# A change to a kernel

A Trainium2 kernel in Tile for eight cores. Each change is traced through the code before it is run; then its result is given, and at the end why.

## The inputs

From the reference program:

~~~python
D_MODEL = 1024
BATCH = 1
SEQ = 512
DEPTH = 1
CHUNK = 64
N_META = 16
HEAD_DIM = 64
D_MIX = D_MODEL
A_HEADS = 8
A_KV_HEADS = 2
A_GROUP = A_HEADS // A_KV_HEADS
WINDOW = 128
WINDOW_CHUNKS = WINDOW // CHUNK
B_HEADS = 8
SB_BLOCK = 128
D_FF = 2816
EPS = 1e-6
A_Q = A_HEADS * HEAD_DIM
A_KV = A_KV_HEADS * HEAD_DIM
B_W = B_HEADS * HEAD_DIM
D_IN = A_Q + 2 * A_KV + 3 * B_W
kernel_name = "hymba_swa_sink_stickbreaking_macaron"
_drawn_inputs = setup_float32
def setup_float32(seed: int = 0) -> dict:
    key = jax.random.key(0)
    ks = jax.random.split(key, 20)
    f32 = jnp.float32
    def w(k, shape, fan_in):
        return jax.random.normal(k, shape, f32) * (fan_in ** -0.5)
    def gain(k, shape):
        return 1.0 + 0.05 * jax.random.normal(k, shape, f32)
    return {
        "x": jax.random.normal(ks[0], (BATCH, SEQ, D_MODEL), f32),
        "meta_tokens": jax.random.normal(ks[1], (N_META, D_MODEL), f32),
        "ffn1_norm_g": gain(ks[2], (DEPTH, D_MODEL)),
        "ffn1_w_gate": w(ks[3], (DEPTH, D_MODEL, D_FF), D_MODEL),
        "ffn1_w_up": w(ks[4], (DEPTH, D_MODEL, D_FF), D_MODEL),
        "ffn1_w_down": w(ks[5], (DEPTH, D_FF, D_MODEL), D_FF),
        "mix_norm_g": gain(ks[6], (DEPTH, D_MODEL)),
        "w_in": w(ks[7], (DEPTH, D_MODEL, D_IN), D_MODEL),
        "q_norm_g": gain(ks[8], (DEPTH, HEAD_DIM)),
        "k_norm_g": gain(ks[9], (DEPTH, HEAD_DIM)),
        "sinks": 0.5 * jax.random.normal(ks[10], (DEPTH, A_HEADS), f32),
        "attn_out_g": gain(ks[11], (DEPTH, A_Q)),
        "sb_out_g": gain(ks[12], (DEPTH, B_W)),
        "w_o": w(ks[13], (DEPTH, D_MIX, D_MODEL), D_MIX),
        "ffn2_norm_g": gain(ks[14], (DEPTH, D_MODEL)),
        "ffn2_w_gate": w(ks[15], (DEPTH, D_MODEL, D_FF), D_MODEL),
        "ffn2_w_up": w(ks[16], (DEPTH, D_MODEL, D_FF), D_MODEL),
        "ffn2_w_down": w(ks[17], (DEPTH, D_FF, D_MODEL), D_FF),
    }
def setup_float32(seed=0):
    import zlib
    import numpy as np
    out = dict(_drawn_inputs(seed))
    spreads = {}
    factors = {'q_norm_g': 2.834, 'ffn2_norm_g': 3.951, 'sinks': 5.575}
    for name, (base, spread) in spreads.items():
        noise = np.random.default_rng([zlib.crc32(name.encode()), seed]).standard_normal(out[name].shape)
        drawn = base * np.exp(spread * noise) if base else spread * noise
        out[name] = __import__('jax').numpy.asarray(drawn.astype(out[name].dtype))
    for name, factor in factors.items():
        out[name] = (out[name] * factor).astype(out[name].dtype)
    return out
def setup_inputs():
    return {k: jnp.asarray(v).astype(jnp.bfloat16) for k, v in setup_float32(0).items()}
~~~

## The kernel

This version passes the check below. Parts that the changes do not touch are left out, as marked.

~~~python
import heapq
import ml_dtypes
import numpy as np
import concourse.bass as bass
from concourse import mybir
G = [list(range(8))]
BF = mybir.dt.bfloat16
F32 = mybir.dt.float32
AF = mybir.ActivationFunctionType
OP = mybir.AluOpType
ET = mybir.EngineType
AX = mybir.AxisListType
ALL = ("core_a", "core_b", "hbm")
EPS = 1e-6
NEG = -1e30
ZMAX = 40.0
def input_shard_spec():
    return {
        "ffn1_w_gate": (None, None, ALL),
        "ffn1_w_up": (None, None, ALL),
        "ffn1_w_down": (None, ALL, None),
        "ffn2_w_gate": (None, None, ALL),
        "ffn2_w_up": (None, None, ALL),
        "ffn2_w_down": (None, ALL, None),
        "w_o": (None, None, ALL),
        "mix_norm_g": (None, ALL),
        "sinks": (None, ALL),
    }
def _alibi_table():
    q = np.arange(128)[:, None]
    c = np.arange(128)[None, :]
    t = np.zeros((128, 320), np.float32)
    for j in range(4):
        t[:, 16 * j : 16 * j + 16] = 16 + 128 * j + q - np.arange(16)[None, :]
    t[:, 64:192] = np.where((q < 64) & (c >= 64), (q + 128) - c, 1e30)
    t[:, 192:320] = np.where((q >= 64) | (c < 64), np.abs(q - c), 1e30)
    return t
def kernel(tc, ins, outs):
    nc = tc.nc
    out = outs[0]
    NTOK = (272, 256)
# ... lines 42 to 58 left out
    with (
        tc.sbuf_pool(name="sb", bufs=1) as sb,
        tc.sbuf_pool(name="wk", bufs=2) as wk,
        tc.psum_pool(name="ps", bufs=1) as ps,
    ):
        def S(shape, dt, name):
            return sb.tile(shape, dt, name=name)
        def MM(name="mm"):
            return ps.tile([128, 512], F32, name=name, tag="mm", bufs=5)
        def ST(name="st"):
            return ps.tile([128, 512], F32, name=name, tag="st", bufs=1)
        def TR(name="tr"):
            return ps.tile([128, 1024], BF, name=name, tag="tr", bufs=1)
        mm = nc.tensor.matmul
        x_sb = S([128, 4, 1024], BF, "x_sb")
        meta = S([16, 1024], BF, "meta")
        x = ins["x"][0].rearrange("(t p) d -> p t d", p=128)
        w1g, w1u = S([128, 8, 352], BF, "w1g"), S([128, 8, 352], BF, "w1u")
        w2g, w2u = S([128, 8, 352], BF, "w2g"), S([128, 8, 352], BF, "w2u")
        w1d, w2d = S([128, 3, 1024], BF, "w1d"), S([128, 3, 1024], BF, "w2d")
        w_in = S([128, 8, 6, 64], BF, "w_in")
        w_o = S([128, 8, 128], BF, "w_o")
        vec1 = S([8, 128], BF, "vec1")
        vec = S([64, 128], BF, "vec")
        I = S([128, 128], BF, "I")[:]
        cst = S([128, 451], BF, "cst")
        ali = S([128, 320], F32, "ali")
        slope = S([128, 1], F32, "slope")
        sink = S([128, 1], BF, "sink")
        x_own = S([128, 4, 128], BF, "x_own")
        meta_own = S([16, 128], BF, "meta_own")
        maskT, tri, ones = cst[:, 0:128], cst[:, 128:256], cst[:, 256:384]
        recv = [S([128, 8, NTOK[h]], BF, f"recv{h}") for h in range(2)]
        hg = [S([128, 8, NTOK[h]], BF, f"hg{h}") for h in range(2)]
        ss1 = [S([128, 8, 3 - h], F32, f"ss1_{h}") for h in range(2)]
        att = [S([128, 8, 256], BF, f"att{h}") for h in range(2)]
        ssa = [S([128, 8, 4], F32, f"ssa_{h}") for h in range(2)]
        h2a = [S([128, 8, 256], BF, f"h2a{h}") for h in range(2)]
# ... lines 97 to 108 left out
        gqk = S([128, 1], F32, "gqk")
        xn = [S([128, 8, NTOK[h]], BF, f"xn{h}") for h in range(2)]
        act1 = [S([128, 3, NTOK[h]], BF, f"act1_{h}") for h in range(2)]
        h1T = [S([128, 256], F32, f"h1T{h}") for h in range(2)]
        qT = [S([128, 256], BF, f"qT{h}") for h in range(2)]
        kT = [S([128, NTOK[h]], BF, f"kT{h}") for h in range(2)]
        vm = S([16, 128], BF, "vm")
        vt = [S([128, 128], BF, f"vt{j}") for j in range(4)]
        act2 = [[S([128, 3, 128], BF, f"act2_{h}{t}") for t in range(2)] for h in range(2)]
        MT = [(0, 128), (128, 128), (256, 96)]
        with tc.collective(replica_groups=G, shared_outs=[t[:] for t in shared], sems=24) as cc:
            sem_i = iter(cc.sems)
            def send(dst, src, **kw):
                s = next(sem_i)
                if not isinstance(dst, bass.AP):
                    dst = dst[:]
                inc = cc.remote_dma_broadcast_einops(dst, src, remote_sem=s, **kw)
                cc.wait_inc(s, inc, acquire=[dst])
            def rs_act(dst, src, w):
                t = wk.tile([128, w], F32, name=f"lnr{w}")
                nc.scalar.activation(t[:], src, AF.Ln)
                nc.scalar.activation(dst, t[:], AF.Exp, scale=-0.5)
            def rs_pool(dst, src, w):
                nc.gpsimd.tensor_tensor(dst, src, mhalf[:].broadcast_to([128, w]), OP.pow)
            D = nc.sync.dma_start
            D(out=x_sb[:, 0, :], in_=x[:, 0, :])
            D(out=I, in_=d_id[:])
            D(out=vec1[:], in_=ins["ffn1_norm_g"][0].rearrange("(k p) -> k p", p=128))
            D(out=x_sb[:, 1, :], in_=x[:, 1, :])
            D(out=meta[:], in_=ins["meta_tokens"][:])
            w1gv = ins["ffn1_w_gate"][0].rearrange("(k p) f -> p k f", p=128)
            for k in range(0, 8, 4):
                D(out=w1g[:, k : k + 4, :], in_=w1gv[:, k : k + 4, :])
            D(out=x_sb[:, 2, :], in_=x[:, 2, :])
            D(out=w1u[:], in_=ins["ffn1_w_up"][0].rearrange("(k p) f -> p k f", p=128))
            D(out=x_sb[:, 3, :], in_=x[:, 3, :])
            def load_down(t, w):
                D(out=t[:, 0:2, :], in_=w[0:256, :].rearrange("(k p) f -> p k f", p=128))
                D(out=t[0:96, 2, :], in_=w[256:352, :])
            load_down(w1d, ins["ffn1_w_down"][0])
            pid = nc.sync.partition_id()
            pid_pool = nc.gpsimd.partition_id()
            D(out=cst[:], in_=d_cb[:])
            nc.vector.memset(vec[:], 1.0)
            D(out=vec[8:16, :], in_=ins["ffn2_norm_g"][0].rearrange("(k p) -> k p", p=128))
            D(out=vec[16:17, :], in_=ins["mix_norm_g"][:])
            for c in range(2):
                D(out=vec[17 + c : 18 + c, 0:64], in_=ins[("q_norm_g", "k_norm_g")[c]][:])
                D(out=vec[32:40, 64 * c : 64 * c + 64], in_=ins[("attn_out_g", "sb_out_g")[c]][0].rearrange("(k p) -> k p", p=64))
            wi = ins["w_in"][0].rearrange("(k p) f -> p k f", p=128)
            offs = [pid * 64, pid * 64 + 768, (pid // 4) * 64 + 512, pid * 64 + 1280, (pid // 4) * 64 + 640, pid * 64 + 1792]
            for i, o in enumerate(offs):
                D(out=w_in[:, :, i, :], in_=wi[:, :, bass.ds(o, 64)])
            D(out=slope[:], in_=d_slope[bass.ds(pid * 128, 128), :])
            D(out=sink[:], in_=ins["sinks"][:].broadcast_to([128, 1]))
            D(out=ali[:], in_=d_ali[:])
            def gate(t):
                nc.vector.memset(t, 0.0)
            def load_w2(part):
                if part == 0:
                    gate(w2g[0:1, 0:1, 0:1])
                    D(out=w2g[:], in_=ins["ffn2_w_gate"][0].rearrange("(k p) f -> p k f", p=128))
                elif part == 1:
                    gate(w2u[0:1, 0:1, 0:1])
                    D(out=w2u[:], in_=ins["ffn2_w_up"][0].rearrange("(k p) f -> p k f", p=128))
                elif part == 2:
                    gate(w_o[0:1, 0:1, 0:1])
                    gate(w_o[64:65, 0:1, 0:1])
                    wo = ins["w_o"][0]
                    D(out=w_o[0:64], in_=wo[0:512].rearrange("(r p) f -> p r f", p=64))
                    D(out=w_o[64:128], in_=wo[512:1024].rearrange("(r p) f -> p r f", p=64))
                else:
                    gate(w2d[0:1, 0:1, 0:1])
                    gate(w2d[0:1, 2:3, 0:1])
                    load_down(w2d, ins["ffn2_w_down"][0])
            dm = S([128, 512], BF, "dm")
            wps = ps.tile([128, 512], F32, name="wps")
            def warm(n, w=512):
                for _ in range(n):
                    mm(wps[:, 0:w], dm[:, 0:128], dm[:, 0:w], start=True, stop=True)
            diag = [S([128, 128], BF, f"diag{i}") for i in range(5)]
            r32 = S([128, 5], F32, "r32")
            rb = S([128, 5], BF, "rb")
            R0 = S([128, 272], BF, "R0")
            ssx = {}
            def stat_a(i):
                ssx[i] = wk.tile([128, 3], F32, name="ssx", bufs=5)
                jb = wk.tile([128, 512], BF, name="jb")
                nc.scalar.activation(jb[:], x_sb[:, i, 512:1024], AF.Square, accum_out=ssx[i][:, 1:2])
            def stat_v(i):
                ss, ja, src = ssx[i], wk.tile([128, 512], BF, name="ja"), x_sb[:, i, 0:512]
                nc.vector.tensor_tensor_reduce(ja[:], src, src, 1.0, 0.0, OP.mult, OP.add, ss[:, 0:1])
                nc.vector.scalar_tensor_tensor(ss[:, 2:3], ss[:, 0:1], 1024 * EPS, ss[:, 1:2], OP.add, OP.add)
                nc.gpsimd.tensor_tensor(r32[:, i : i + 1], ss[:, 2:3], mhalf[:], OP.pow)
            def stat(i):
                stat_a(i)
                stat_v(i)
            def stat_meta():
                ss = wk.tile([128, 3], F32, name="ssx", bufs=5)
                jb = wk.tile([16, 1024], BF, name="jm", bufs=1)
                nc.scalar.activation(jb[:], meta[:], AF.Square, accum_out=ss[0:16, 0:1])
                nc.gpsimd.tensor_scalar(ss[0:16, 2:3], ss[0:16, 0:1], 1024 * EPS, None, OP.add)
                nc.gpsimd.tensor_tensor(r32[0:16, 4:5], ss[0:16, 2:3], mhalf[0:16], OP.pow)
            def mkdiag(i):
                n = 128 if i < 4 else 16
                (nc.gpsimd if i == 4 else nc.vector).tensor_scalar(diag[i][0:n, 0:n], I[0:n, 0:n], r32[0:n, i : i + 1], 32.0, OP.mult, OP.mult)
            def xt(h, i, c0, plan):
                for k0, nk, dve in plan:
                    p = MM("xt")
                    for k in range(nk):
                        mm(p[:, 128 * k : 128 * k + 128], x_sb[:, i, 128 * (k0 + k) : 128 * (k0 + k + 1)], diag[i][:] if h else I, start=True, stop=True)
                    if dve:
                        nc.vector.tensor_tensor(xn[h][:, k0 : k0 + nk, c0 : c0 + 128], p[:, 0 : 128 * nk].rearrange("p (k t) -> p k t", k=nk), gT1[:, k0 : k0 + nk].unsqueeze(2).broadcast_to([128, nk, 128]), OP.mult)
                    else:
                        for k in range(nk):
                            nc.scalar.activation(xn[h][:, k0 + k, c0 : c0 + 128], p[:, 128 * k : 128 * k + 128], AF.Copy, scale=gT1[:, k0 + k : k0 + k + 1])
            def xt_meta():
                p = MM("xtm")
                for k in range(8):
                    mm(p[:, 16 * k : 16 * k + 16], meta[:, 128 * k : 128 * k + 128], I[0:16, 0:16], start=True, stop=True)
                nc.vector.tensor_tensor(xn[0][:, :, 0:16], p[:, 0:128].rearrange("p (k t) -> p k t", k=8), gT1[:].unsqueeze(2).broadcast_to([128, 8, 16]), OP.mult)
            def row_scales():
                nc.vector.tensor_scalar(rb[:], r32[:], 32.0, None, OP.mult)
                s = ST()
                mm(s[:, 0:16], rb[0:16, 4:5].broadcast_to([16, 128]), I[0:16, 0:16], start=True, stop=True)
                for i in range(2):
                    mm(s[:, 16 + 128 * i : 144 + 128 * i], rb[:, i : i + 1].broadcast_to([128, 128]), I, start=True, stop=True)
                nc.vector.tensor_copy(R0[:], s[:, 0:272])
            def gu_tile(p, wt, xin, n, m):
                o, w = MT[m]
                for k in range(8):
                    mm(p[0:w, 0:n], wt[:, k, o : o + w], xin[:, k, :], start=(k == 0), stop=(k == 7))
            sgt, sgs = {}, {}
            def ffn1_sg(m):
                w = MT[m][1]
                nc.vector.tensor_tensor(sgs[m][0:w], sgs[m][0:w], R0[0:w], OP.mult)
            def ffn1_gu(h, kind, m):
                ffn1_mm(h, kind, m)
                ffn1_ev(h, kind, m)
            def ffn1_mm(h, kind, m):
                p = MM("gu")
                sgt[h, kind, m] = p
                gu_tile(p, w1g if kind == "g" else w1u, xn[h], NTOK[h], m)
            def ffn1_ev(h, kind, m):
                n, w = NTOK[h], MT[m][1]
                p = sgt[h, kind, m]
                if kind == "g":
                    t = wk.tile([128, 272], BF, name="sg", bufs=4)
                    sgt[h, m] = t
                    if h:
                        nc.scalar.activation(t[0:w, 0:n], p[0:w, 0:n], AF.Silu)
                        return
                    gr = wk.tile([128, 272], F32, name="gr")
                    nc.vector.tensor_tensor(gr[0:w], p[0:w, 0:n], R0[0:w], OP.mult)
                    nc.scalar.activation(t[0:w], gr[0:w], AF.Silu)
                    sgs[m] = t
                else:
                    nc.vector.tensor_tensor(act1[h][0:w, m, :], p[0:w, 0:n], sgt[h, m][0:w, 0:n], OP.mult)
            dd = {}
            def down1(h, f):
                n = NTOK[h]
                if f == 0:
                    dd[h] = sb.tile([128, 8, n], BF, name=f"d1_{h}", tag="big", bufs=2)
                d = dd[h]
                p = MM("dn")
                for kk, (o, w) in enumerate(MT):
                    mm(p[:, 0:n], w1d[0:w, kk, 128 * f : 128 * f + 128], act1[h][0:w, kk, :], start=(kk == 0), stop=(kk == 2))
                if f % 2:
                    nc.scalar.activation(d[:, f, :], p[:, 0:n], AF.Copy)
                else:
                    nc.vector.tensor_copy(d[:, f, :], p[:, 0:n])
                if f == 7:
                    send(recv[h], d[:], rearrange="R (g c) S f -> S (R c) g f", sizes={"c": 16})
            pj = {}
            def reduce1(h):
                n = NTOK[h]
                p = MM("red")
                o = n - 256
                if h == 0:
                    mm(p[:, 0:16], meta_own[:], I[0:16, 0:16], start=True, stop=False)
                for t in range(2):
                    mm(p[:, o + 128 * t : o + 128 * t + 128], x_own[:, 2 * h + t, :], I, start=h == 1 and t == 0, stop=False)
                for i in range(2):
                    for j in range(4):
                        mm(p[32 * j : 32 * j + 32, 0:n], cst[:, 384 + 32 * i : 416 + 32 * i], recv[h][:, 2 * j + i, :], start=False, stop=i == 1, tile_position=(0, 32 * j))
                pj[h, "red"] = p
            def reduce_ev(h):
                n = NTOK[h]
                p = pj[h, "red"]
                pay = S([128, n], BF, f"pay1_{h}")
                sq = wk.tile([128, 272], BF, name="sq")
                pj[h, "sq"] = sq
                nc.scalar.activation(pay[:], p[:, 0:n], AF.Copy, scale=gT[:, 16:17])
                nc.scalar.activation(sq[:, 0:n], p[:, 0:n], AF.Square, scale=1 / 32)
                send(hg[h], pay[:], repeat="R p f -> S p R f")
            def reduce_keep(h):
                nc.vector.tensor_copy(h1T[h][:], pj[h, "red"][:, NTOK[h] - 256 : NTOK[h]])
            def col_sums(sq, c0s, rhs, w, name, dst):
                s = ST()
                for i, c0 in enumerate(c0s):
                    mm(s[:, w * i : w * i + w], sq[:, c0 : c0 + 128], rhs, start=True, stop=True)
                n = w * len(c0s)
                so = S([128, n], F32, name)
                nc.vector.tensor_scalar(so[:], s[:, 0:n], EPS / 8, None, OP.add)
                send(dst, so[:], repeat="R p f -> S p R f")
            def reduce_ss(h):
                c0s = [c0 for _, c0, _ in proj_tiles(h)]
                col_sums(pj[h, "sq"], c0s, ones[:, 0:1], 1, f"so1_{h}", ss1[h])
            def sum_r(src, w):
                t = wk.tile([128, w], F32, name=f"sr{w}")
                nc.vector.tensor_reduce(t[:], src[:].rearrange("p r t -> p t r"), AX.X, OP.add)
                return t
            def proj_tiles(h):
                o = NTOK[h] - 256
                lst = [(2 * h + t, o + 128 * t, 128) for t in range(2)]
                return [(-1, 0, 16)] + lst if h == 0 else lst
            def proj_mm(h, i):
                j, c0, w = proj_tiles(h)[i]
                p = MM("pj")
                f0 = 2 if j < 0 else 0
                for k in range(8):
                    mm(p[0:w, 64 * f0 : 256], hg[h][:, k, c0 : c0 + w], w_in[:, k, f0:4, :], start=(k == 0), stop=(k == 7))
                pj[h, i] = p
            def proj_v(h, i):
                j, c0, w = proj_tiles(h)[i]
                if i == 0:
                    pj[h, "v"] = MM("pjv")
                p = pj[h, "v"]
                for k in range(8):
                    mm(p[0:w, 128 * i : 128 * i + 128], hg[h][:, k, c0 : c0 + w], w_in[:, k, 4:6, :], start=(k == 0), stop=(k == 7))
            def proj_vev(h, i):
                j, c0, w = proj_tiles(h)[i]
                dst = vm if j < 0 else vt[j]
                nc.scalar.activation(dst[:], pj[h, "v"][0:w, 128 * i : 128 * i + 128], AF.Copy, scale=pj[h, "y"][0:w, i, 1:2])
            def proj_r(h):
                nt = len(proj_tiles(h))
                ms = sum_r(ss1[h], nt)
                pj[h, "s"] = ms
                v = wk.tile([128, 3, 4], F32, name="vn")
                nc.vector.memset(v[:], 1.0)
                nc.vector.tensor_copy(v[:, 0:nt].rearrange("p t (c a) -> p t c a", a=2)[:, :, :, 1], ms[:, 0:nt].unsqueeze(2).broadcast_to([128, nt, 2]))
                pj[h, "vn"] = v
                pj[h, "y"] = wk.tile([128, 3, 4], F32, name="yn")
            def proj_sq(h, i):
                j, c0, w = proj_tiles(h)[i]
                p = pj[h, i]
                junk = wk.tile([128, 64], BF, name="junkp")
                msq = wk.tile([128, 2], F32, name="msq", bufs=3)
                cs = (1,) if j < 0 else (0, 1)
                for c in cs:
                    nc.scalar.activation(junk[0:w], p[0:w, 128 * c : 128 * c + 64], AF.Square, scale=0.125, accum_out=msq[0:w, c : c + 1])
                ms = pj[h, "s"][0:w, i : i + 1]
                v2 = pj[h, "vn"][0:w, i].rearrange("p (c a) -> p c a", a=2)
                nc.vector.scalar_tensor_tensor(v2[:, cs[0] :, 0], ms.broadcast_to([w, len(cs)]), EPS, msq[0:w, cs[0] :], OP.mult, OP.add)
            def proj_pow(h, i0, n):
                v, y = pj[h, "vn"], pj[h, "y"]
                nc.scalar.activation(v[:, i0 : i0 + n], v[:, i0 : i0 + n], AF.Ln)
                nc.scalar.activation(y[:, i0 : i0 + n], v[:, i0 : i0 + n], AF.Exp, scale=-0.5)
            def proj_scale(h, i):
                j, c0, w = proj_tiles(h)[i]
                p, y = pj[h, i], pj[h, "y"]
                qk = wk.tile([128, 4, 64], BF, name="qk", bufs=3)
                f0 = 2 if j < 0 else 0
                nc.vector.tensor_tensor(qk[0:w, f0:], p[0:w, 64 * f0 : 256].rearrange("p (a b) -> p a b", b=64), y[0:w, i, f0:].unsqueeze(2).broadcast_to([w, 4 - f0, 64]), OP.mult)
                pj[h, "qk", i] = qk
            def proj_T(h, i):
                j, c0, w = proj_tiles(h)[i]
                if i == 0:
                    pj[h, "tr"] = ps.tile([128, 1024], BF, name="trq", tag="st" if h else "tr", bufs=1)
                    pj[h, "trk"] = ps.tile([128, 1024], BF, name="trk", tag="mm", bufs=5)
                tr, trk, qk = pj[h, "tr"], pj[h, "trk"], pj[h, "qk", i]
                o = NTOK[h] - 256
                qk2 = qk[:].rearrange("p a b -> p (a b)")
                if j >= 0:
                    nc.tensor.transpose(tr[:, c0 - o : c0 - o + 128], qk2[:, 0:128], I)
                nc.tensor.transpose(trk[:, c0 : c0 + w], qk2[0:w, 128:256], I[0:w, 0:w])
            def proj_ev(h):
                tr = pj[h, "tr"]
                nc.scalar.activation(kT[h][:], pj[h, "trk"][:, 0 : NTOK[h]], AF.Copy)
                nc.vector.tensor_scalar(qT[h][:], tr[:, 0:256], gqk[:], None, OP.mult)
            at = {}
            def key(h, b):
                if b < 0:
                    return kT[0][:, 0:16], 16, vm
                return (kT[0][:, 16 + 128 * b : 144 + 128 * b] if b < 2 else kT[1][:, 128 * (b - 2) : 128 * (b - 1)]), 128, vt[b]
            GRP = [[(1, 0), (0, 128)], [(-1, 0)]], [[(3, 0), (2, 128)], [(1, 0), (0, 256)], [(-1, 0)]]
            def gcol(h, b):
                return 128 if b == 2 * h + 1 else 0
            def b_z(h, g):
                z = MM("z")
                w = 0
                for b, o in GRP[h][g]:
                    kt, n, _ = key(h, b)
                    q0 = gcol(h, b)
                    for c in range(q0, 256, 128) if b >= 2 * h else (0,):
                        wd = 128 if b >= 2 * h else 256
                        dg = b >= 2 * h and c == 128 * (b - 2 * h)
                        zz = z[0:n, o + c - q0 : o + c - q0 + wd]
                        mm(zz, kt[64:128], qT[h][64:128, c : c + wd], start=True, stop=not dg)
                        if dg:
                            mm(zz, I, maskT, start=False, stop=True)
                    w = o + 256 - q0
                e = wk.tile([128, 512], F32, name=f"e{g}", bufs=1)
                nc.vector.tensor_scalar(e[0:n, 0:w], z[0:n, 0:w], ZMAX, None, OP.min)
                at[h, "e", g] = (e, n, w)
            def b_e(h, g):
                e, n, w = at[h, "e", g]
                nc.scalar.activation(e[0:n, 0:w], e[0:n, 0:w], AF.Exp)
            def b_l(h, g):
                e, n, w = at[h, "e", g]
                sp = wk.tile([128, 512], BF, name=f"sp{g}", bufs=1)
                nc.scalar.activation(sp[0:n, 0:w], e[0:n, 0:w], AF.Ln, bias=1.0)
                for b, o in GRP[h][g]:
                    at[h, "sp", b] = (sp, o)
            def b_decay(h, g):
                e, n, w = at[h, "e", g]
                s = MM("S")
                for b, o in GRP[h][g]:
                    q0 = gcol(h, b)
# ... lines 428 to 437 left out
                    seq = full[:1] + half + full[1:]
                    for idx, (l, r, q1) in enumerate(seq):
                        mm(s[0:n, o + q1 - q0 : o + 256 - q0], l, r, start=idx == 0, stop=idx == len(seq) - 1)
                at[h, "S", g] = s
            def b_P(h, g):
                e, n, w = at[h, "e", g]
                s = at[h, "S", g]
                P = wk.tile([128, 512], F32, name="P", bufs=3)
                at[h, "P", g] = P
                nc.scalar.activation(P[0:n, 0:w], s[0:n, 0:w], AF.Exp, scale=-1.0)
            def b_a(h, g, eng):
                e, n, w = at[h, "e", g]
                P = at[h, "P", g]
                a = wk.tile([128, 512], BF, name=f"a{g}", bufs=1)
                eng.tensor_tensor(a[0:n, 0:w], e[0:n, 0:w], P[0:n, 0:w], OP.mult)
                for b, o in GRP[h][g]:
                    at[h, "a", b] = (a, o)
            def a_scores(h, jj):
                a_scores_mm(h, jj)
                a_scores_ev(h, jj)
# ... lines 458 to 472 left out
            def a_scores_ev(h, jj):
                j = 2 * h + jj
                na = 144 if j == 0 else 272
                sa = at[h, "sa", jj]
                nm = wk.tile([128, 4], F32, name="nm", bufs=4)
                nc.vector.tensor_tensor_reduce(sc[j][:, 0:na], sa[:, 0:na], bias[:, j, 0:na], -1.0, sc[j][:, na : na + 1], OP.add, OP.min, nm[:, 0:1])
                at[h, "nm", jj] = nm
            def a_exp(h, jj):
                j = 2 * h + jj
                na = 144 if j == 0 else 272
                nm = at[h, "nm", jj]
                pa = wk.tile([128, 273], BF, name="pa", bufs=2)
                nc.scalar.activation(pa[:, 0 : na + 1], sc[j][:, 0 : na + 1], AF.Exp, scale=-1.0, bias=nm[:, 0:1], accum_out=nm[:, 1:2])
                at[h, "pa", jj] = pa
            def a_nrm(h, jj):
                j = 2 * h + jj
                na = 144 if j == 0 else 272
                nm, pa = at[h, "nm", jj], at[h, "pa", jj]
                nc.vector.reciprocal(nm[:, 2:3], nm[:, 1:2])
                nc.vector.tensor_scalar(pa[:, 0:na], pa[:, 0:na], nm[:, 2:3], None, OP.mult)
            def a_trans(h, jj):
# ... lines 494 to 496 left out
                if h and jj:
                    tr, b0 = ps.tile([128, 1024], BF, name="trp1", tag="mm", bufs=5), 0
# ... lines 499 to 506 left out
            def a_tev(h, jj):
                j = 2 * h + jj
                nb = 1 if j == 0 else 2
                tr, b0 = at[h, "tr", jj]
                tA = wk.tile([128, 384], BF, name="tA", bufs=2)
                nc.vector.tensor_copy(tA[:, 0 : 128 * nb], tr[:, b0 : b0 + 128 * nb])
                nc.vector.tensor_copy(tA[0:16, 256:384], tr[0:16, b0 + 256 : b0 + 384])
                at[h, "tA", jj] = tA
            def values(h):
                oT = MM("oT")
                at[h, "o"] = oT
                A, B = [], []
# ... lines 519 to 537 left out
            def att_send(h):
                oT = at[h, "o"]
                pay = S([128, 256], BF, f"paya_{h}")
                sq = wk.tile([128, 272], BF, name="sq")
                nc.scalar.activation(pay[:], oT[:, 0:256], AF.Copy)
                send(att[h], pay[:], repeat="R p f -> S p R f")
                if h:
                    nc.scalar.activation(sq[:, 0:256], pay[:], AF.Square)
                else:
                    nc.gpsimd.tensor_tensor(sq[:, 0:256], pay[:], pay[:], OP.mult)
                at[h, "sq"] = sq
            def att_ss(h):
                col_sums(at[h, "sq"], (0, 128), cst[:, 449:451], 2, f"soa_{h}", ssa[h])
            op = {}
            def out_mm(h):
                pA, pB = MM("pA"), MM("pB")
                for t in range(2):
                    c = slice(128 * t, 128 * t + 128)
                    for r in range(8):
                        mm(pA[:, c], att[h][0:64, r, c], w_o[0:64, r, :], start=(r == 0), stop=(r == 7))
                        mm(pB[:, c], att[h][64:128, r, c], w_o[64:128, r, :], start=(r == 0), stop=(r == 7))
                op[h, "p"] = pA, pB
            def out_ev(h):
                pA, pB = op[h, "p"]
                sA = wk.tile([128, 256], BF, name="sA", bufs=1)
                sB = wk.tile([128, 256], BF, name="sB", bufs=1)
                if h:
                    nc.vector.tensor_copy(sA[:], pA[:, 0:256])
                else:
                    nc.scalar.activation(sA[:], pA[:, 0:256], AF.Copy)
                nc.scalar.activation(sB[:], pB[:, 0:256], AF.Copy)
                op[h, "s"] = sA, sB
            def out_r(h, rs):
                y = wk.tile([128, 4], F32, name="yo")
                rs(y[:], sum_r(ssa[h], 4)[:], 4)
                op[h, "y"] = y
            def out_dg(h):
                y = op[h, "y"]
                dg = wk.tile([128, 4, 128], BF, name="dg", bufs=1)
                for i in range(4):
                    if i % 2:
                        nc.scalar.activation(dg[:, i, :], I, AF.Copy, scale=y[:, i : i + 1])
                    else:
                        nc.vector.tensor_scalar(dg[:, i, :], I, y[:, i : i + 1], None, OP.mult)
                op[h, "dg"] = dg
            def out_rb(h):
                out_rb_mm(h)
                out_rb_ev(h)
            def out_rb_mm(h):
                dg, (sA, sB) = op[h, "dg"], op[h, "s"]
                s = MM("rab")
                op[h, "rab"] = s
                for t in range(2):
                    c = slice(128 * t, 128 * t + 128)
                    mm(s[:, c], sA[:, c], dg[:, 2 * t, :], start=True, stop=False)
                    mm(s[:, c], sB[:, c], dg[:, 2 * t + 1, :], start=False, stop=True)
            def out_rb_ev(h):
                s = op[h, "rab"]
                pay = S([128, 256], BF, f"pay2_{h}")
                nc.vector.tensor_tensor(pay[:], s[:, 0:256], h1T[h][:], OP.add)
                send(h2a[h], pay[:], repeat="R p f -> S p R f")
                op[h, "pay"] = pay
            def out_ss(h):
                out_sq(h)
                out_st(h)
            def out_sq(h):
                sq = wk.tile([128, 272], BF, name="sq")
                pay = op[h, "pay"]
                if h:
                    nc.scalar.activation(sq[:, 0:256], pay[:], AF.Square)
                else:
                    nc.gpsimd.tensor_tensor(sq[:, 0:256], pay[:], pay[:], OP.mult)
                op[h, "sq"] = sq
            def out_st(h):
                col_sums(op[h, "sq"], (0, 128), cst[:, 448:449], 1, f"so2_{h}", ss2[h])
            f2 = {}
            def f_mm(h, kind, t):
                p = MM("gu2")
                f2[h, kind, t] = p
                w = w2g if kind == "g" else w2u
                for k in range(8):
                    mm(p[:, 0:352], h2a[h][:, k, 128 * t : 128 * t + 128], w[:, k, :], start=(k == 0), stop=(k == 7))
            def f_r(h, rs):
                y = wk.tile([128, 2], F32, name="y2")
                rs(y[:], sum_r(ss2[h], 2)[:], 2)
                f2[h, "y"] = y
            def f_s(h, t):
                sg = wk.tile([128, 352], BF, name="sg2")
                f2[h, "sg", t] = sg
                nc.scalar.activation(sg[:], f2[h, "g", t][:, 0:352], AF.Silu, scale=f2[h, "y"][:, t : t + 1])
            def f_a(h, t):
                a = wk.tile([128, 352], BF, name="ac2")
                f2[h, "a", t] = a
                for c in (slice(0, 256), slice(256, 352)) if h and t else (slice(0, 352),):
                    nc.vector.scalar_tensor_tensor(a[:, c], f2[h, "u", t][:, c], f2[h, "y"][:, t : t + 1], f2[h, "sg", t][:, c], OP.mult, OP.mult)
            def f_T(h, t):
                a = f2[h, "a", t]
                if t == 0:
                    f2[h, "T"] = TR("trf")
                pt = f2[h, "T"]
                pu = ps.tile([128, 1024], BF, name="trg", tag="st", bufs=1)
                for c in range(2):
                    nc.tensor.transpose(pt[:, 256 * t + 128 * c : 256 * t + 128 * c + 128], a[:, 128 * c : 128 * c + 128], I)
                nc.tensor.transpose(pu[0:96, 0:128], a[:, 256:352], I)
                nc.vector.tensor_copy(act2[h][t][:, 0:2, :], pt[:, 256 * t : 256 * t + 256].rearrange("p (c n) -> p c n", c=2))
                nc.scalar.activation(act2[h][t][0:96, 2, :], pu[0:96, 0:128], AF.Copy)
            def down2(h, t, c):
                if t == 0 and c == 0:
                    f2[h, "d"] = sb.tile([128, 2, 1024], BF, name=f"d2_{h}", tag="big", bufs=2)
                d = f2[h, "d"]
                a = act2[h][t]
                if h == 1 and t == 1:
                    pp = MM("d2a"), MM("d2b")
                    for i, p in enumerate(pp):
                        o2 = 512 * c + 256 * i
                        for kk, (o, w) in enumerate(MT):
                            mm(p[:, 0:256], a[0:w, kk, :], w2d[0:w, kk, o2 : o2 + 256], start=(kk == 0), stop=(kk == 2))
                    nc.vector.tensor_copy(d[:, t, 512 * c : 512 * c + 256], pp[0][:, 0:256])
                    nc.scalar.activation(d[:, t, 512 * c + 256 : 512 * c + 512], pp[1][:, 0:256], AF.Copy)
                    send(rcl[c], d[:, t, 512 * c : 512 * c + 512], rearrange="R (S a) f -> S (R a) f")
                    return
                p = MM("d2")
                for kk, (o, w) in enumerate(MT):
                    mm(p[:], a[0:w, kk, :], w2d[0:w, kk, 512 * c : 512 * c + 512], start=(kk == 0), stop=(kk == 2))
                if c:
                    nc.scalar.activation(d[:, t, 512 * c : 512 * c + 512], p[:], AF.Copy)
# ... lines 664 to 666 left out
            def fin_own(h):
                mine = bass.ds(pid_pool * 16, 16)
                for q in range(4):
                    src = h2a[h][:, 2 * q : 2 * q + 2, :].rearrange("p i (t m) -> p i t m", t=2)
                    nc.gpsimd.tensor_copy(h2z[h][:, 2 * q : 2 * q + 2, :, 16 * (q % 2) : 16 * (q % 2) + 16], src[:, :, :, mine])
            def fin_res(h):
                p = MM("res")
                for x in range(2):
                    for q in range(2):
                        for t in range(2):
                            for c in range(2):
                                r0 = 64 * t + 32 * c
                                mm(p[r0 : r0 + 32, 128 * x : 128 * x + 128], h2z[h][:, 4 * c + 2 * q + x, t, :], I, start=q == 0, stop=q == 1, tile_position=(0, r0))
                res = S([128, 256], F32, f"res{h}")
                nc.scalar.activation(res[:], p[:, 0:256], AF.Copy)
                f2[h, "res"] = res
                f2[h, "o"] = S([128, 256], BF, f"o{h}")
            def fin_out(h, t, q, src):
                dst = out[0, 256 * h + 128 * t : 256 * h + 128 * t + 128, 256 * q : 256 * q + 256].rearrange("(r a) x -> a r x", a=16)
                nc.sync.dma_start(out=dst, in_=src)
            def fin_sum(h, t, cs, rc):
                p = MM("fin")
                for q in range(2):
                    for c in cs:
                        r0 = 64 * t + 32 * c
                        mm(p[r0 : r0 + 32, 0:256], cst[:, 384 + 32 * q : 416 + 32 * q], rc(c, q), start=q == 0, stop=q == 1, tile_position=(0, r0))
                rows = slice(64 * t + 32 * cs[0], 64 * t + 32 * cs[-1] + 32)
                o = f2[h, "o"][rows]
                nc.vector.tensor_tensor(o, p[rows, 0:256], f2[h, "res"][rows], OP.add)
                return o
            def final(h, t):
                o = fin_sum(h, t, (0, 1), lambda c, q: rcd[h][t][:, 512 * c + 256 * q : 512 * c + 256 * q + 256])
                send(fin[h][t], o, repeat="R p f -> S p R f")
                for q in range(4):
                    fin_out(h, t, q, fin[h][t][16 * q : 16 * q + 16])
            def final_last(c):
                o = fin_sum(1, 1, (c,), lambda c, q: rcl[c][:, 256 * q : 256 * q + 256])
                send(fil[c], o, repeat="R p f -> S p R f")
                for q in range(2):
                    fin_out(1, 1, 2 * c + q, fil[c][16 * q : 16 * q + 16])
            def spread(t0, t1, fns):
                n = len(fns)
                for i, f in enumerate(fns):
                    yield t0 + (t1 - t0) * i / max(n, 1)
                    f()
            L = lambda f, *a: lambda: f(*a)
            GU0 = [("g", 0), ("g", 1), ("g", 2), ("u", 0), ("u", 1), ("u", 2)]
            GU = [("g", 0), ("u", 0), ("g", 1), ("u", 1), ("g", 2), ("u", 2)]
            rsA = rs_act
            def fold_u(eng, ks):
                for k in ks:
                    eng.tensor_scalar(w2u[:, k, :], w2u[:, k, :], gT[:, 8 + k : 9 + k], None, OP.mult)
            def fold_o(eng, ks):
                for k in ks:
                    eng.tensor_scalar(w_o[:, k, :], w_o[:, k, :], gT[:, 32 + k : 33 + k], None, OP.mult)
            def chain0():
                yield 0
                nc.vector.memset(dm[:], 0.0)
                nc.vector.memset(mhalf[:], -0.5)
                nc.scalar.preload_act_table_set("silu_and_others")
                nc.vector.memset(r32[:], 1.0)
                warm(4)
                yield 2
                stat(0)
                pv = TR("pv")
                nc.tensor.transpose(pv[:, 0:8], vec1[:], I[0:8, 0:8])
                nc.vector.tensor_copy(gT1[:], pv[:, 0:8])
                xt(0, 0, 16, [(0, 4, True)])
                stat_a(1)
                xt(0, 0, 16, [(4, 4, False)])
                xt(0, 1, 144, [(0, 4, True), (4, 2, True), (6, 2, False)])
                xt_meta()
                warm(1)
                stat_v(1)
                stat_meta()
                for m in range(3):
                    ffn1_mm(0, "g", m)
                stat(2)
                row_scales()
                mkdiag(2)
                ffn1_mm(0, "u", 0)
                stat_a(3)
                ffn1_ev(0, "g", 0)
                stat_v(3)
                ffn1_ev(0, "g", 1)
                ffn1_ev(0, "g", 2)
                ffn1_sg(0)
                ffn1_ev(0, "u", 0)
                mkdiag(3)
                ffn1_mm(0, "u", 1)
                ffn1_sg(1)
                ffn1_ev(0, "u", 1)
                ffn1_mm(0, "u", 2)
                ffn1_sg(2)
                ffn1_ev(0, "u", 2)
                yield from spread(13.7, 17.0, [L(down1, 0, f) for f in range(8)])
                load_w2(0)
                yield 20.4
                reduce1(0)
                reduce_ev(0)
                reduce_keep(0)
                yield 21.0
                reduce_ss(0)
                load_w2(1)
            def chain1():
                plan = [(0, 4, True), (4, 4, False)]
                yield 12.7
                xt(1, 2, 0, plan)
                yield 13.2
                xt(1, 3, 128, plan)
                yield from spread(17.1, 24.5, [L(ffn1_gu, 1, *a) for a in GU])
            def mid():
                yield 26.0
                nc.scalar.preload_act_table_set("natural_log_exp_and_others")
                proj_mm(0, 0)
                proj_r(0)
                load_w2(2)
                proj_sq(0, 0)
                proj_mm(0, 1)
                proj_sq(0, 1)
                proj_mm(0, 2)
                proj_pow(0, 0, 2)
                proj_scale(0, 0)
                proj_scale(0, 1)
                proj_sq(0, 2)
                proj_pow(0, 2, 1)
                for f in range(2):
                    down1(1, f)
                fold_u(nc.gpsimd, range(4))
                proj_scale(0, 2)
                load_w2(3)
# ... lines 798 to 803 left out
                for f in range(4, 8):
                    down1(1, f)
                fold_u(nc.gpsimd, range(4, 7))
                b_z(0, 0)
                b_z(0, 1)
# ... lines 809 to 824 left out
                b_P(0, 1)
                b_a(0, 0, nc.gpsimd)
                b_a(0, 1, nc.gpsimd)
                reduce1(1)
                reduce_ev(1)
# ... lines 830 to 892 left out
                nc.scalar.preload_act_table_set("silu_and_others")
                b_a(1, 2, nc.gpsimd)
                b_a(1, 1, nc.vector)
                a_trans(1, 0)
# ... lines 897 to 979 left out
~~~

## The check

Each version is built for the chip and then run in the instruction-level simulator with its race detector on. The run must end, and the outputs must be finite and agree with the reference within bounds. A version can fail by a data race, a semaphore race, a deadlock, NaN or inf, wrong values, a read of memory that it has not written, or a refusal by the build. The simulator fills memory that was never written with NaN and refuses most reads of bytes that still belong to an earlier tile. Tile gives a tile its slot at its first write; tiles of one tag take their slots in the order in which the code first writes them, while other ready work may be reordered; a deadlock over slots is found when the kernel is built. The race detector takes semaphore waits and drains, with what follows from them, as order. Queue order serves between TensorE's matmuls and transposes, except in the row-tile case below; on another engine it does not order a compute instruction's write after an earlier compute instruction's read, whatever the distance. It also counts as data races, when nothing orders them, two engines on one PSUM bank and 32-partition quadrant, reads included; two matmuls from different row tiles of one tiling mode into one bank and quadrant; and two Pool instructions in which different Q7 cores both read or both write the same 16 partitions, the cores being counted from each operand's start partition. A wait on an engine's compute instruction covers its earlier compute instructions. Most reads of SBUF or PSUM bytes last written under another tensor's name are refused, padding included.

## Change 1, to the kernel above

~~~diff
--- before.py
+++ after.py
@@ -75,7 +75,7 @@
         x = ins["x"][0].rearrange("(t p) d -> p t d", p=128)
         w1g, w1u = S([128, 8, 352], BF, "w1g"), S([128, 8, 352], BF, "w1u")
         w2g, w2u = S([128, 8, 352], BF, "w2g"), S([128, 8, 352], BF, "w2u")
-        w1d, w2d = S([128, 3, 1024], BF, "w1d"), S([128, 3, 1024], BF, "w2d")
+        w1d, w2d = S([128, 4, 1024], BF, "w1d"), S([128, 3, 1024], BF, "w2d")
         w_in = S([128, 8, 6, 64], BF, "w_in")
         w_o = S([128, 8, 128], BF, "w_o")
         vec1 = S([8, 128], BF, "vec1")
@@ -145,7 +145,11 @@
             def load_down(t, w):
                 D(out=t[:, 0:2, :], in_=w[0:256, :].rearrange("(k p) f -> p k f", p=128))
                 D(out=t[0:96, 2, :], in_=w[256:352, :])
-            load_down(w1d, ins["ffn1_w_down"][0])
+            wd = ins["ffn1_w_down"][0]
+            D(out=w1d[:, 0:2, :], in_=wd[0:256, :].rearrange("(k p) f -> p k f", p=128))
+            for c in range(2):
+                D(out=w1d[64 * c : 64 * c + 64, 2, :], in_=wd[256:320, :])
+                D(out=w1d[64 + 32 * c : 96 + 32 * c, 3, :], in_=wd[320:352, :])
             pid = nc.sync.partition_id()
             pid_pool = nc.gpsimd.partition_id()
             D(out=cst[:], in_=d_cb[:])
@@ -234,36 +238,74 @@
                 for i in range(2):
                     mm(s[:, 16 + 128 * i : 144 + 128 * i], rb[:, i : i + 1].broadcast_to([128, 128]), I, start=True, stop=True)
                 nc.vector.tensor_copy(R0[:], s[:, 0:272])
-            def gu_tile(p, wt, xin, n, m):
-                o, w = MT[m]
+            RX = S([128, 272], BF, "RX")
+            def fold_scales():
+                for c in range(2):
+                    nc.gpsimd.tensor_copy(RX[64 * c : 64 * c + 64, 0:136], R0[64 * c : 64 * c + 64, 136 * c : 136 * c + 136])
+                for q in range(4):
+                    c = q % 2
+                    nc.gpsimd.tensor_copy(RX[32 * q : 32 * q + 32, 136:272], R0[32 * q : 32 * q + 32, 136 * c : 136 * c + 136])
+            sgt, sgp = {}, {}
+            def ffn1_mm(h, kind, m):
+                n = NTOK[h]
+                wt, xin = (w1g if kind == "g" else w1u), xn[h]
+                if m < 2:
+                    p = sgp[h, kind, m] = MM("gu")
+                    for k in range(8):
+                        mm(p[:, 0:n], wt[:, k, 128 * m : 128 * m + 128], xin[:, k, :], start=(k == 0), stop=(k == 7))
+                    return
+                if kind == "g":
+                    sgp[h, 2] = MM("gu")
+                p, w = sgp[h, 2], n // 2
+                o = 0 if kind == "g" else n
                 for k in range(8):
-                    mm(p[0:w, 0:n], wt[:, k, o : o + w], xin[:, k, :], start=(k == 0), stop=(k == 7))
-            sgt, sgs = {}, {}
+                    for c in range(2):
+                        mm(p[64 * c : 64 * c + 64, o : o + w], wt[:, k, 256:320], xin[:, k, w * c : w * c + w], start=(k == 0), stop=(k == 7), tile_position=(0, 64 * c))
+            def ffn1_mm32(h):
+                n = NTOK[h]
+                p, w = sgp[h, 2], n // 2
+                for k in range(8):
+                    for q in range(4):
+                        wt, c = (w1g, w1u)[q // 2], q % 2
+                        mm(p[32 * q : 32 * q + 32, w:n], wt[:, k, 320:352], sx(h, k, c), start=(k == 0), stop=(k == 7), tile_position=(0, 32 * q))
+            def sx(h, k, c):
+                w = NTOK[h] // 2
+                return xn[h][:, k, w * c : w * c + w]
+            def ffn1_g(h, m):
+                n = NTOK[h]
+                p = sgp[h, 2] if m == 2 else sgp[h, "g", m]
+                t = sgt[h, m] = wk.tile([128, 272], BF, name="sg", bufs=3)
+                src = p
+                if h == 0:
+                    src = wk.tile([128, 272], F32, name="gr")
+                    nc.vector.tensor_tensor(src[:], p[:, 0:n], RX[:] if m == 2 else R0[:], OP.mult)
+                if m < 2:
+                    nc.scalar.activation(t[:, 0:n], src[:, 0:n], AF.Silu)
+                else:
+                    nc.scalar.activation(t[:, 0 : n // 2], src[:, 0 : n // 2], AF.Silu)
+                    nc.scalar.activation(t[64:128, n // 2 : n], src[0:64, n // 2 : n], AF.Silu)
             def ffn1_sg(m):
-                w = MT[m][1]
-                nc.vector.tensor_tensor(sgs[m][0:w], sgs[m][0:w], R0[0:w], OP.mult)
-            def ffn1_gu(h, kind, m):
-                ffn1_mm(h, kind, m)
-                ffn1_ev(h, kind, m)
-            def ffn1_mm(h, kind, m):
-                p = MM("gu")
-                sgt[h, kind, m] = p
-                gu_tile(p, w1g if kind == "g" else w1u, xn[h], NTOK[h], m)
-            def ffn1_ev(h, kind, m):
-                n, w = NTOK[h], MT[m][1]
-                p = sgt[h, kind, m]
-                if kind == "g":
-                    t = wk.tile([128, 272], BF, name="sg", bufs=4)
-                    sgt[h, m] = t
-                    if h:
-                        nc.scalar.activation(t[0:w, 0:n], p[0:w, 0:n], AF.Silu)
-                        return
-                    gr = wk.tile([128, 272], F32, name="gr")
-                    nc.vector.tensor_tensor(gr[0:w], p[0:w, 0:n], R0[0:w], OP.mult)
-                    nc.scalar.activation(t[0:w], gr[0:w], AF.Silu)
-                    sgs[m] = t
+                t = sgt[0, m]
+                if m < 2:
+                    nc.vector.tensor_tensor(t[:], t[:], R0[:], OP.mult)
                 else:
-                    nc.vector.tensor_tensor(act1[h][0:w, m, :], p[0:w, 0:n], sgt[h, m][0:w, 0:n], OP.mult)
+                    nc.vector.tensor_tensor(t[:, 0:136], t[:, 0:136], RX[:, 0:136], OP.mult)
+                    nc.vector.tensor_tensor(t[64:128, 136:272], t[64:128, 136:272], RX[64:128, 136:272], OP.mult)
+            def ffn1_a(h, m):
+                n, t = NTOK[h], sgt[h, m]
+                if m < 2:
+                    nc.vector.tensor_tensor(act1[h][:, m, :], sgp[h, "u", m][:, 0:n], t[:, 0:n], OP.mult)
+                else:
+                    p, w = sgp[h, 2], n // 2
+                    nc.vector.tensor_tensor(act1[h][:, 2, 0:w], p[:, n : n + w], t[:, 0:w], OP.mult)
+                    nc.vector.tensor_tensor(act1[h][64:128, 2, w:n], p[64:128, w:n], t[64:128, w:n], OP.mult)
+            def ffn1_half1(m):
+                ffn1_mm(1, "g", m)
+                if m == 2:
+                    ffn1_mm32(1)
+                ffn1_g(1, m)
+                ffn1_mm(1, "u", m)
+                ffn1_a(1, m)
             dd = {}
             def down1(h, f):
                 n = NTOK[h]
@@ -271,8 +313,14 @@
                     dd[h] = sb.tile([128, 8, n], BF, name=f"d1_{h}", tag="big", bufs=2)
                 d = dd[h]
                 p = MM("dn")
-                for kk, (o, w) in enumerate(MT):
-                    mm(p[:, 0:n], w1d[0:w, kk, 128 * f : 128 * f + 128], act1[h][0:w, kk, :], start=(kk == 0), stop=(kk == 2))
+                fs, w = slice(128 * f, 128 * f + 128), n // 2
+                for kk in range(2):
+                    mm(p[:, 0:n], w1d[:, kk, fs], act1[h][:, kk, :], start=(kk == 0), stop=False)
+                for c in range(2):
+                    mm(p[:, w * c : w * c + w], w1d[64 * c : 64 * c + 64, 2, fs], act1[h][64 * c : 64 * c + 64, 2, 0:w], start=False, stop=False, tile_position=(64 * c, 0))
+                for c in range(2):
+                    r = slice(64 + 32 * c, 96 + 32 * c)
+                    mm(p[:, w * c : w * c + w], w1d[r, 3, fs], act1[h][r, 2, w:n], start=False, stop=c == 1, tile_position=(64 + 32 * c, 0))
                 if f % 2:
                     nc.scalar.activation(d[:, f, :], p[:, 0:n], AF.Copy)
                 else:
@@ -710,8 +758,6 @@
                     yield t0 + (t1 - t0) * i / max(n, 1)
                     f()
             L = lambda f, *a: lambda: f(*a)
-            GU0 = [("g", 0), ("g", 1), ("g", 2), ("u", 0), ("u", 1), ("u", 2)]
-            GU = [("g", 0), ("u", 0), ("g", 1), ("u", 1), ("g", 2), ("u", 2)]
             rsA = rs_act
             def fold_u(eng, ks):
                 for k in ks:
@@ -743,22 +789,24 @@
                     ffn1_mm(0, "g", m)
                 stat(2)
                 row_scales()
+                fold_scales()
                 mkdiag(2)
                 ffn1_mm(0, "u", 0)
                 stat_a(3)
-                ffn1_ev(0, "g", 0)
+                ffn1_g(0, 0)
                 stat_v(3)
-                ffn1_ev(0, "g", 1)
-                ffn1_ev(0, "g", 2)
+                ffn1_g(0, 1)
+                ffn1_mm32(0)
+                ffn1_g(0, 2)
+                ffn1_mm(0, "u", 2)
+                ffn1_mm(0, "u", 1)
                 ffn1_sg(0)
-                ffn1_ev(0, "u", 0)
                 mkdiag(3)
-                ffn1_mm(0, "u", 1)
                 ffn1_sg(1)
-                ffn1_ev(0, "u", 1)
-                ffn1_mm(0, "u", 2)
+                ffn1_a(0, 0)
                 ffn1_sg(2)
-                ffn1_ev(0, "u", 2)
+                ffn1_a(0, 2)
+                ffn1_a(0, 1)
                 yield from spread(13.7, 17.0, [L(down1, 0, f) for f in range(8)])
                 load_w2(0)
                 yield 20.4
@@ -774,7 +822,7 @@
                 xt(1, 2, 0, plan)
                 yield 13.2
                 xt(1, 3, 128, plan)
-                yield from spread(17.1, 24.5, [L(ffn1_gu, 1, *a) for a in GU])
+                yield from spread(17.1, 24.5, [L(ffn1_half1, m) for m in range(3)])
             def mid():
                 yield 26.0
                 nc.scalar.preload_act_table_set("natural_log_exp_and_others")
~~~

### Trace

1. Hunks in order.
 - `w1d` grows from [128, 3, 1024] to [128, 4, 1024] BF.
 - The load of `ffn1_w_down` becomes one D for rows 0:256 plus, for c in 0..1, a D of rows 256:320 into partitions 64c and a D of rows 320:352 into partitions 64+32c of slab 3.
 - New tile `RX` [128, 272] with six Pool copies. `gu_tile`, `ffn1_ev` and `ffn1_gu` go. New are a split `ffn1_mm`, `ffn1_mm32`, `sx`, `ffn1_g`, `ffn1_a` and `ffn1_half1`. Tag `sg` goes from 4 bufs to 3.
 - `down1` now issues six matmuls into one `MM("dn")` bank, four with `tile_position`.
 - `GU0` and `GU` go; `chain0` and `chain1` call the new helpers.

2. `w1d` contents. Slab 2: partitions 0:64 and 64:128 both hold rows 256:320. Slab 3: partitions 64:96 and 96:128 both hold rows 320:352; partitions 0:64 stay unwritten. Does any read touch slab 3 below 64? The only read is `w1d[r, 3, fs]` with r = 64:96 or 96:128, so none does. Growth is 2048 bytes per partition for `w1d`, 544 for `RX`, less 544 for the dropped `sg` buffer. The total cannot be formed from the printed lines.

3. Gate/up tile m = 2 in PSUM, h = 0, n = 272, w = 136. Columns: gate features 256:320 in 0:136, the 32-wide features in 136:272, up features 256:320 in 272:408. At 408 fp32 that is 1632 bytes, inside one 2 KiB bank. Do the three groups clear each other's bits mid-sum? `ffn1_mm(0, "g", 2)` runs all of k = 0..7 before `ffn1_mm32(0)` starts, and that finishes before `ffn1_mm(0, "u", 2)`. A start clears bits, not data, so the finished columns survive. Inside one group, c = 0 writes quadrants 0–1 and c = 1 quadrants 2–3; in `ffn1_mm32` each q has its own quadrant. These are column tiles over all 128 rows, and column tiles may share a bank on disjoint partitions. Sound.

4. Layout of the values. Token half c of features 256:320 lies on partitions 64c..64c+63. In columns w:n, q = 0, 1 are gate halves 0, 1 and q = 2, 3 are up halves 0, 1. `t[64:128, n // 2 : n]` takes Silu of `src[0:64, n // 2 : n]`, moving gates onto partitions 64:128, where `p[64:128, w:n]` has the matching ups. `act1[h][64:128, 2, w:n]` therefore holds half 0 on 64:96 and half 1 on 96:128. `down1` reads r = 64+32c for output columns w*c, which agrees. Algebra holds.

5. Scales. `RX` columns 0:136 take R0 columns 136c on partitions 64c; columns 136:272 take half q % 2 on partitions 32q. `R0` has the same value on every partition, so both products in `ffn1_g` and `ffn1_sg` pair each token with its own scale. `fold_scales` runs after `row_scales`, so R0 is written first, and all of RX is covered.

6. Pool copies of step 5, by core. The check counts cores from an operand's start partition. The c = 0 copy covers 0:64, cores 0–3, so partitions 32:48 fall to core 2. The q = 1 copy starts at 32, so the same partitions fall to core 0. Both copies read R0 there and both write RX there. Does anything wait between them? The reads make no dependency, and the RX columns (0:136 and 136:272) are disjoint. No printed line forces a semaphore wait between the two; whether Tile adds one for another reason is not shown. The Trainium skill's GPSIMD page says consecutive Pool instructions are not a barrier between cores. This is a possible race, left open here.

7. Slots. h = 0 takes MM slots for g0, g1, g2, u0, u1; u2 lives in g2's tile. That is five tiles against 5 bufs, and g0 is freed by `ffn1_g(0, 0)`, g1 by `ffn1_g(0, 1)`. Earlier xt tiles are freed by their evacuations, which wait on none of these. `sg` with 3 bufs holds m = 0..2 of h = 0, and h = 1 comes after the `ffn1_a` calls that release them. `gr` rotates over the default 2 buffers, each read at once by Silu. No cycle appears.

8. PSUM readers of the shared m = 2 bank. `ffn1_g(0, 2)` reads p on VectorE before `ffn1_mm(0, "u", 2)` writes it; Tile serializes pairs of different engines on one bank of a tensor, so no conflict arises. For h = 1 ScalarE reads in `ffn1_g(1, 2)`, before the u matmuls; same reasoning.

9. `down1`, first trip h = 0, f = 0. `p = MM("dn")`, w = 136. Matmuls, all writing 128 output partitions of that bank:
 - kk = 0 and 1: rows 0:128, columns 0:272, start only on kk = 0.
 - c = 0: `tile_position=(64 * c, 0)` = (0, 0), operands on partitions 0:64, columns 0:136.
 - c = 1: position (64, 0), operands on partitions 64:128, columns 136:272.
 - then (64, 0) with rows 64:96, columns 0:136, and (96, 0) with rows 96:128, columns 136:272.
 Operand starts match the positions. Accumulation bits are set for all 272 columns by kk = 0, so the sums alone would be right.

10. Are c = 0 and c = 1 of step 9 ordered? They are two row tiles of one 64-row mode, into the same bank and all four quadrants. TensorE queue order is excluded across row tiles by the check. The Trainium skill's PSUM page says different row tiles cannot access one bank at the same time and that software must synchronise them; it records the collision error or silently wrong sums. Could disjoint columns save it? The rule goes by bank and quadrant, and both matmuls cover quadrants 0–3 of the same bank. Could Tile add a wait? Two TensorE instructions get queue order only, and Tile's account excepts exactly two row tiles into one bank, asking for a PSUM tile each. No matmul waits on another engine between them: all six write one tile and the evacuation comes only after. Nothing closes it.

11. The 32-row pair, (64, 0) and (96, 0), repeats the fault. Middle trip f = 4 is identical apart from `fs`. Last trip h = 1, f = 7 has w = 128: columns 0:128 and 128:256, again one bank. `out_mm` by contrast puts its 0:64 and 64:128 row tiles into separate `pA` and `pB`.

12. Left out: prep, values, b_z, a_trans, b_decay, a_scores_mm and down2 hold lines not printed; no judgement rests on them.

13. Weighing. Build legality, values, slots and initialisation raise no fault in the printed lines. The Pool copies of step 6 are a possible race, met earlier in time. The row-tile pairs in `down1` are unordered on every schedule, from its first call. Both lead to the same class, so the forecast is a data race on a PSUM bank.

Verdict before the run: it fails with a data race (chance of passing: 4 in 100).

### Result

The version failed with a data race.

~~~text
concourse.bass_interp.WorkerRaceCondition: Worker process crashed during simulation: 1 (exit code 1), 2 (exit code 1), 3 (exit code 1), 4 (exit code 1), 5 (exit code 1), 6 (exit code 1), 7 (exit code 1), 8 (exit code 1)
Worker 1 raised bass_rust.PsumBankConflict: PSUM bank conflict (core 0): PE WRITE(dn_489) and the earlier PE WRITE(dn_489) both use PSUM bank 3, partitions 0-31, and nothing orders them: the earlier instruction is PE instruction #298 and engine PE is only synchronized with PE instructions through #258. PSUM collision: two Tensor Engine matmuls from different row tiles (stationary operands at SBUF partitions 0 and 64, tiling mode 64x128) write the same PSUM bank quadrant (partitions 0-127 and 0-127) without ordering. The PE array runs different row tiles of one tiling mode concurrently; on trn2 [cut]
Prior Instruction I-492 :  PE Matmult out=[dt.float32@dn_489_set:[[512, 128], [1, 136]]] in=[dt.bfloat16@act1_0_159_set+544:[[816, 64], [1, 136]], dt.bfloat16@w1d_109_set+2048:[[4096, 64], [1, 128]]] start_tensor_calc=False stop_tensor_calc=False tile_size=(64, 128) tile_position=(0, 0) ldweights=False  layer=timed_kernel
Current Instruction I-493 :  PE Matmult out=[dt.float32@dn_489_set+136:[[512, 128], [1, 136]]] in=[dt.bfloat16@act1_0_159_set+52768:[[816, 64], [1, 136]], dt.bfloat16@w1d_109_set+264192:[[4096, 64], [1, 128]]] start_tensor_calc=False stop_tensor_calc=False tile_size=(64, 128) tile_position=(64, 0) ldweights=False  layer=timed_kernel
Prior Instruction Traceback:
File "kernel.py", line 1024, in kernel
heapq.heappush(q, (next(g), i, g))
File "kernel.py", line 810, in chain0
yield from spread(13.7, 17.0, [L(down1, 0, f) for f in range(8)])
File "kernel.py", line 759, in spread
f()
~~~

## Trying a fix

Steps 9 to 11 found this fault. I-492 is the c = 0 matmul at (0, 0), columns 0:136 of dn_489; I-493 is c = 1 at (64, 0), offset 136. PE is synchronized only through #258, before #298. A bank per token half separates the 64-row and 32-row pairs. The message's end is cut.

~~~diff
--- before.py
+++ after.py
@@ -313,17 +313,16 @@
                     dd[h] = sb.tile([128, 8, n], BF, name=f"d1_{h}", tag="big", bufs=2)
                 d = dd[h]
-                p = MM("dn")
+                pp = MM("dna"), MM("dnb")
                 fs, w = slice(128 * f, 128 * f + 128), n // 2
                 for kk in range(2):
-                    mm(p[:, 0:n], w1d[:, kk, fs], act1[h][:, kk, :], start=(kk == 0), stop=False)
+                    for c in range(2):
+                        mm(pp[c][:, 0:w], w1d[:, kk, fs], act1[h][:, kk, w * c : w * c + w], start=(kk == 0), stop=False)
                 for c in range(2):
-                    mm(p[:, w * c : w * c + w], w1d[64 * c : 64 * c + 64, 2, fs], act1[h][64 * c : 64 * c + 64, 2, 0:w], start=False, stop=False, tile_position=(64 * c, 0))
+                    mm(pp[c][:, 0:w], w1d[64 * c : 64 * c + 64, 2, fs], act1[h][64 * c : 64 * c + 64, 2, 0:w], start=False, stop=False, tile_position=(64 * c, 0))
                 for c in range(2):
                     r = slice(64 + 32 * c, 96 + 32 * c)
-                    mm(p[:, w * c : w * c + w], w1d[r, 3, fs], act1[h][r, 2, w:n], start=False, stop=c == 1, tile_position=(64 + 32 * c, 0))
-                if f % 2:
-                    nc.scalar.activation(d[:, f, :], p[:, 0:n], AF.Copy)
-                else:
-                    nc.vector.tensor_copy(d[:, f, :], p[:, 0:n])
+                    mm(pp[c][:, 0:w], w1d[r, 3, fs], act1[h][r, 2, w:n], start=False, stop=True, tile_position=(64 + 32 * c, 0))
+                nc.vector.tensor_copy(d[:, f, 0:w], pp[0][:, 0:w])
+                nc.scalar.activation(d[:, f, w:n], pp[1][:, 0:w], AF.Copy)
                 if f == 7:
                     send(recv[h], d[:], rearrange="R (g c) S f -> S (R c) g f", sizes={"c": 16})
~~~

Each bank now sees one row tile per tiling mode, its own start, and 136 or 128 columns; the two copies fill all of d. New risks: two mm slots of five per call, beside projection tiles in mid, and a 64-row tile followed by a 32-row tile at another row in one bank, which differ in mode. The Pool copies of step 6 precede I-492 through RX and act1 and raised nothing. A pass is more likely than not. Chance of passing: 77 in 100.

The patched version passed the check.

The check reports no unordered pair, and five `mm` slots suffice; the patched version was not run on a chip. It cures the fault and keeps folded layout and both row-tile pairs. It gives up full-width matmuls, eight per `down1` call instead of six, and takes a second bank and both evacuation engines each call. In `fold_scales` the cores of two copies differ on 32:64 and on 96:128 and no printed line orders them, yet the check reported nothing there.

## Why change 1 failed

The rule goes by bank and quadrant: queue order does not serve between row tiles of one tiling mode, and disjoint columns do not help. It stands in the check and on the Trainium skill's PSUM page. Before the change each contraction in `down1` started at partition 0, so no second row tile existed.

The fault is real on trn2: that page records error 1004 at four or more fp32 columns per matmul; these write 136.

The trace in hindsight. The forecast was right; steps 9 and 10 decided it. Recounted: 408 × 4 = 1632 bytes; 1024 × 2 = 2048 more for `w1d`; 544 for `RX`, less one `sg` buffer of 544. These agree, as does step 4's layout.

Step 12 is false in part: `b_z` is printed in full, no printed line names `prep`, and `mid`, which does hold left-out lines, is missing from its list. The forecast did not rest on this.

Step 6 left the Pool copies in `fold_scales` open. `RX` feeds `ffn1_g(0, 2)` and so the `act1` slab that the first row tile reads: the copies had run before the report and raised nothing. The patched version keeps them and passed. Why the check accepted them is not printed. The second pair of step 11, (64, 0) and (96, 0), was not reached in the failing run; the patched version gives its two matmuls separate banks as well.

To carry over. When a change splits a contraction over partition ranges with different row positions, check that no two row tiles of one tiling mode write the same PSUM bank and quadrant with only queue order between them; disjoint columns do not separate them. A bank for each such row tile is one way.
